# A change to a kernel

A Trainium2 kernel in raw Bass. Each change is traced through the code before it is run; then its result is given, and at the end why.

## The inputs

From the reference program:

~~~python
D_MODEL = 1024
BATCH = 1
SEQ = 256
DEPTH = 1
GRID_W = 64
HEAD_DIM = 64
N_Q_HEADS = 8
N_KV_HEADS = 2
Q_PER_KV = N_Q_HEADS // N_KV_HEADS
ATTN_WIDTH = N_Q_HEADS * HEAD_DIM
KV_WIDTH = N_KV_HEADS * HEAD_DIM
ROPE_THETA = 10000.0
Q_BLOCK = 128
HYENA_WIDTH = D_MODEL // 2
HYENA_ORDER = 2
SHORT_CONV = 3
FILTER_EMB = 33
FILTER_HIDDEN = 64
FAST_DECAY_PCT = 0.3
SLOW_DECAY_PCT = 1.5
DECAY_TARGET = 1e-2
N_BRANCHES = 2
IN_COLS = 3 * HYENA_WIDTH + ATTN_WIDTH + 2 * KV_WIDTH + N_BRANCHES * D_MODEL
N_EXPERTS = 32
TOP_K = 4
D_FF = D_MODEL
SWIGLU_LIMIT = 7.0
SWIGLU_ALPHA = 1.702
MOE_BLOCK = 256
EPS = 1e-6
kernel_name = "hybrid_hyena_gqa_axialrope_moe_encoder"
_drawn_inputs = setup_inputs
def setup_inputs(seed: int = 0) -> dict:
    key = jax.random.key(seed)
    ks = jax.random.split(key, 32)
    f32 = jnp.float32
    def nrm(k, shape, scale):
        return jax.random.normal(k, shape, f32) * scale
    Dp = DEPTH
    return {
        "x": jax.random.normal(ks[0], (BATCH, SEQ, D_MODEL), f32),
        "norm1_g": 1.0 + nrm(ks[1], (Dp, D_MODEL), 0.02),
        "w_in": nrm(ks[2], (Dp, D_MODEL, IN_COLS), D_MODEL ** -0.5),
        "conv_w": nrm(ks[3], (Dp, SHORT_CONV, 3 * HYENA_WIDTH), SHORT_CONV ** -0.5),
        "conv_b": nrm(ks[4], (Dp, 3 * HYENA_WIDTH), 0.02),
        "filt_w1": nrm(ks[5], (Dp, FILTER_EMB, FILTER_HIDDEN), FILTER_EMB ** -0.5),
        "filt_b1": nrm(ks[6], (Dp, FILTER_HIDDEN), 0.1),
        "filt_freq1": 1.0 + nrm(ks[7], (Dp, FILTER_HIDDEN), 0.05),
        "filt_w2": nrm(ks[8], (Dp, FILTER_HIDDEN, FILTER_HIDDEN), FILTER_HIDDEN ** -0.5),
        "filt_b2": nrm(ks[9], (Dp, FILTER_HIDDEN), 0.1),
        "filt_freq2": 1.0 + nrm(ks[10], (Dp, FILTER_HIDDEN), 0.05),
        "filt_w3": nrm(ks[11], (Dp, FILTER_HIDDEN, HYENA_ORDER * 2 * HYENA_WIDTH), FILTER_HIDDEN ** -0.5),
        "filt_b3": nrm(ks[12], (Dp, HYENA_ORDER * 2 * HYENA_WIDTH), 0.02),
        "hyena_d": nrm(ks[13], (Dp, HYENA_ORDER, HYENA_WIDTH), 0.5),
        "q_norm_g": 1.0 + nrm(ks[14], (Dp, HEAD_DIM), 0.02),
        "k_norm_g": 1.0 + nrm(ks[15], (Dp, HEAD_DIM), 0.02),
        "w_hyena_up": nrm(ks[16], (Dp, HYENA_WIDTH, D_MODEL), HYENA_WIDTH ** -0.5),
        "w_attn_up": nrm(ks[17], (Dp, ATTN_WIDTH, D_MODEL), ATTN_WIDTH ** -0.5),
        "w_out": nrm(ks[18], (Dp, D_MODEL, D_MODEL), D_MODEL ** -0.5),
        "norm2_g": 1.0 + nrm(ks[19], (Dp, D_MODEL), 0.02),
        "router_w": nrm(ks[20], (Dp, D_MODEL, N_EXPERTS), D_MODEL ** -0.5),
        "router_b": nrm(ks[21], (Dp, N_EXPERTS), 0.01),
        "expert_w1": nrm(ks[22], (Dp, N_EXPERTS, D_MODEL, 2 * D_FF), D_MODEL ** -0.5),
        "expert_b1": nrm(ks[23], (Dp, N_EXPERTS, 2 * D_FF), 0.02),
        "expert_w2": nrm(ks[24], (Dp, N_EXPERTS, D_FF, D_MODEL), D_FF ** -0.5),
        "expert_b2": nrm(ks[25], (Dp, N_EXPERTS, D_MODEL), 0.02),
    }
def setup_inputs(seed=0):
    import zlib
    import numpy as np
    out = dict(_drawn_inputs(seed))
    spreads = {}
    factors = {'conv_b': 3.158,
     'filt_freq1': 3.629,
     'filt_freq2': 12.937,
     'filt_b3': 13.785,
     'q_norm_g': 4.266,
     'k_norm_g': 4.262,
     'expert_b1': 5.161,
     'expert_b2': 5.931}
    for name, (base, spread) in spreads.items():
        noise = np.random.default_rng([zlib.crc32(name.encode()), seed]).standard_normal(out[name].shape)
        drawn = base * np.exp(spread * noise) if base else spread * noise
        out[name] = __import__('jax').numpy.asarray(drawn.astype(out[name].dtype))
    for name, factor in factors.items():
        out[name] = (out[name] * factor).astype(out[name].dtype)
    return out
~~~

## The kernel

This version passes the check below. Parts that the changes do not touch are left out, as marked.

~~~python
from contextlib import ExitStack
import numpy as np
import concourse.bass as bass
from concourse import mybir
from concourse.alu_op_type import AluOpType as ALU
ACT = mybir.ActivationFunctionType
AX = mybir.AxisListType
F32 = mybir.dt.float32
F32R = mybir.dt.float32r
BF16 = mybir.dt.bfloat16
I32 = mybir.dt.int32
U32 = mybir.dt.uint32
ds = bass.ds
P = 128
T = 256
TT = T // P
D = 1024
KD = D // P
HW = 512
NH, NKV, HD = 8, 2, 64
QPK = NH // NKV
NE, TOPK = 32, 4
FF = 1024
EPS = 1e-6
LIMIT, ALPHA = 7.0, 1.702
FEMB, FHID = 33, 64
NDFT = 2 * T - 1
SLOTS = 64
SLOT = 2048
NSLOT = 16
CHUNKS = 12
GROUP = 4
TURNS = NE // GROUP
NLIST = 32
NWIN = T // SLOTS
PI = 3.14159274
PI_IN = 3.1415925
PI2_A, PI2_B, PI2_C = 6.28125, 1.9340515136718750e-03, 1.2556659146e-06
C_ID, C_TRI, C_IOTA, C_WK = 0, 128, 256, 512
C_COS, C_SIN, C_IOL, C_E, C_BASE, C_ID4, C_ONE, C_IOE = 514, 578, 642, 674, 675, 676, 708, 836
C_FEAT = 868
C_COLS = C_FEAT + T
def tables():
# ... lines 44 to 53 left out
    col = np.tile(np.arange(64, dtype=np.float32), T // 64)
# ... lines 55 to 61 left out
    c[:, C_ID4:C_ID4 + NE] = np.tile(np.eye(NE), (P // NE, 1))
# ... lines 63 to 81 left out
GROUPS = (
# ... lines 83 to 99 left out
BANK = {g: n % 8 for n, g in enumerate(GROUPS)}
BANK |= {"wo00": 0, "wo01": 1, "wo10": 2, "th00": 4, "th01": 5, "wo11": 3, "th10": 6, "th11": 7,
         "lg": 4, "lt": 5, "rk": 6, "lp": 5, "ls": 4}
ORDER = list(BANK)
NTH = {g: sum(BANK[x] == BANK[g] for x in ORDER[:n + 1]) for n, g in enumerate(ORDER)}
UNITS = [("v0", "z1"), ("v1", "z3"), ("q0", "q0"), ("q1", "q1"), ("kv", "kv1"), ("x10", "z5"), ("x11", "z7"),
         ("x20", "z9"), ("x21", "z11")] + [(f"gh{i}", f"gh{i}") for i in range(4)] + [(f"ga{i}", f"ga{i}") for i in range(4)]
UNITS += [("hu0", "uh1"), ("hu1", "uh3"), ("au0", "ua1"), ("au1", "ua3")]
UNIT = {name: n for n, (name, _) in enumerate(UNITS)}
UNIT_RAW = (10, 11, 12) * 4 + (0, 1, 2, 10, 11) + (8, 9, 4, 5)
UNIT_HI, U_LO = (13, 14), 15
UP_HI = 3
U_HI = 10240
OUT_SLOTS = (10, 11, 12, 15)
def hybrid_block(nc, x, norm1_g, w_in, conv_w, conv_b, filt_w1, filt_b1, filt_freq1, filt_w2,
                 filt_b2, filt_freq2, filt_w3, filt_b3, hyena_d, q_norm_g, k_norm_g, w_hyena_up,
                 w_attn_up, w_out, norm2_g, router_w, router_b, expert_w1, expert_b1, expert_w2,
                 expert_b2, c_tab, c_dft, c_decay, out):
    with ExitStack() as ctx:
        def sb(name, shape, dt=F32):
            return ctx.enter_context(nc.sbuf_tensor(name, shape, dt))
        def sem(name):
            return ctx.enter_context(nc.semaphore(name))
        ps = ctx.enter_context(nc.psum_tensor("ps", [P, 8, 512], F32))
        ring_at = -(-nc.sbuf_base // 32) * 32
        ring = sb("ring", [P, NSLOT * SLOT])
        shared_at = -(-nc.sbuf_base // 32) * 32
        shared = sb("shared", [P, 14336])
        slotr = {s: nc.alloc_sbuf_tensor_at(f"slot{s}_parts", [P, SLOT], F32R, offset=ring_at + s * SLOT * 4)
                 for s in sorted({*UNIT_RAW, *UNIT_HI, U_LO, UP_HI})}
        restr = nc.alloc_sbuf_tensor_at("mixer_rests", [P, 2048], F32R, offset=shared_at + 12288 * 4)
        uparts = nc.alloc_sbuf_tensor_at("u_parts", [P, 2048], F32R, offset=shared_at + U_HI * 4)
        xh = sb("xh", [P, TT, D])
        tab = sb("tab", [P, C_FEAT])
        dft = sb("dft", [P, 4 * T])
        b1p = sb("b1p", [P, 2 * FF], BF16)
        selB = sb("selB", [P, 2, SLOTS], BF16)
# ... lines 137 to 154 left out
        olist = sb("olist", [1, 2 * NLIST + 8], I32)
        def ringw(slot, off, n, parts=P):
            return ring[0:parts, slot * SLOT + off:slot * SLOT + off + n]
        def sh(off, n, parts=P):
            return shared[0:parts, off:off + n]
# ... lines 160 to 201 left out
        ghy = sh(4096, 2048).rearrange("p (m t) -> p m t", m=8)
        gat = sh(6144, 2048).rearrange("p (m t) -> p m t", m=8)
        mT = sh(8192, 2048).rearrange("p (m t) -> p m t", m=8)
        uhi = uparts[:].rearrange("p (k t) -> p k t", k=8)
        ulo = slotr[U_LO][:].rearrange("p (k t) -> p k t", k=8)
        x2z = zz[8:12]
        x2hi, yhi = (slotr[UP_HI][:, 1024 * a:1024 * a + 1024].rearrange("p (k t) -> p k t", k=4) for a in range(2))
        x2lo, ylo = (restr[:, 1024 * a:1024 * a + 1024].rearrange("p (k t) -> p k t", k=4) for a in range(2))
        sq = [sh(4096 + 640 * t, 640) for t in range(2)]
        fsum = sh(8192, 2048).rearrange("p (t o n) -> p t o n", t=2, o=2)
        absf = sh(0, 4096).rearrange("p (t o d n) -> p t o d n", t=2, o=2, d=2)
        habs = sh(6144, 1024).rearrange("p (o n) -> p o n", o=2)
        rinv = sh(7168, 1024).rearrange("p (o n) -> p o n", o=2)
# ... lines 215 to 239 left out
        drained = [sem(f"bank_drained{b}") for b in range(8)]
        in_x = [sem(f"in_x{t}") for t in range(TT)]
        in_ident = sem("in_ident")
        in_tab = sem("in_tab")
        in_name = {n: sem("in_" + n) for n in
                   ("g1b", "feats", "rows", "fw1", "fw2", "fw3", "b3", "fvec", "decay", "dft", "dbc", "qkg", "b1", "rw", "rb", "g2b", "b2")}
        in_unit = [sem(f"in_unit{i}") for i in range(6)]
        in_out = [sem(f"in_w_out{i}") for i in range(4)]
        unit_hi, unit_lo = sem("unit_rounded"), [sem(f"unit_rest{i}") for i in range(2)]
        uhi_ready = sem("u_rounded")
        x2_hi, x2_lo = sem("hyena_out_rounded"), sem("hyena_out_rest")
        y_hi = sem("attention_out_rounded")
        q_left = sem("unit_q0_used")
        dve_step = sem("dve_step")
        pool_step = sem("pool_step")
        x_ss = sem("x_sumsq")
        x_std = sem("x_std")
        x_var = sem("x_var")
        u_ready = sem("u_ready")
# ... lines 259 to 300 left out
        out_ready, out_stored = sem("out_ready"), sem("out_stored")
        def wait_filled(eng, g):
            eng.wait_ge(filled[BANK[g]], NTH[g])
        def wait_drained(eng, g):
            eng.wait_ge(drained[BANK[g]], NTH[g])
        def drains(ins, g):
            ins.then_inc(drained[BANK[g]], 1)
        def unit_raw(n):
            return ringw(UNIT_RAW[n], 0, 2048)
        def unit_parts(n):
            return [slotr[s][:] for s in (UNIT_HI[n % 2], UNIT_RAW[n])]
        def wait_unit_used(eng, n):
            if UNITS[n][0] == "q0":
                eng.wait_ge(q_left, 1)
            else:
                wait_filled(eng, UNITS[n][1])
        def chunk_src(e, part):
            if part < 8:
                src = expert_w1[0, ds(e, 1), P * part:P * part + P, :]
                return src.rearrange("o p n -> (o p) n")
            m = part - 8
            src = expert_w2[0, ds(e, 1), 2 * P * m:2 * P * (m + 1), :]
            return src.rearrange("o (k p) n -> p (o k) n", k=2)
        def slot_dst(slot, part):
            dst = ring[:, slot * SLOT:(slot + 1) * SLOT]
            return dst if part < 8 else dst.rearrange("p (k n) -> p k n", k=2)
        def take_parts(eng, t):
            eng.wait_ge(hi_ready, t + 1)
            eng.tensor_tensor(resid[t], hn[:, t, :], parts[:, 0, t, :], ALU.subtract).then_inc(res_ready[t], 1)
            if t == 0:
                third_part(eng, t)
        def third_part(eng, t):
            eng.wait_ge(mid16_ready, t + 1)
            eng.tensor_tensor(parts[:, 2, t, :], resid[t], parts[:, 1, t, :], ALU.subtract).then_inc(lo_ready[t], 1)
            eng.wait_ge(lo_ready[t], 1)
        def rest_of_unit(eng, n):
            eng.wait_ge(unit_hi, n + 1)
            rounded, rest = unit_parts(n)
            eng.tensor_tensor(rest, unit_raw(n), rounded.bitcast(F32), ALU.subtract).then_inc(unit_lo[n % 2], 1)
        NCH = NE * CHUNKS
        block = ctx.enter_context(nc.Block())
        @block.sync
        def _(sp):
# ... lines 344 to 348 left out
            c_g = c_kv + 2 * NKV * HD
            cols = {"v": 0, "x1": HW, "x2": 2 * HW, "q": 3 * HW, "gh": c_g, "ga": c_g + D}
            def load_unit(n):
                name = UNITS[n][0]
                if UNIT_RAW[n] in UNIT_RAW[:n]:
                    wait_unit_used(sp, max(m for m in range(n) if UNIT_RAW[m] == UNIT_RAW[n]))
                done = in_unit[n % 6]
                if name[1] == "u":
                    half = slice(512 * int(name[2]), 512 * int(name[2]) + 512)
                    dst = unit_raw(n).rearrange("p (k n) -> p k n", k=4)
                    if name[0] == "h":
                        sp.dma_start(dst, w_hyena_up[0, :, half].rearrange("(k p) n -> p k n", p=P)).then_inc(done, 16)
                        return
                    for g in range(NKV):
                        sp.dma_start(dst[HD * g:HD * g + HD], w_attn_up[0, g * QPK * HD:(g + 1) * QPK * HD, half]
                                     .rearrange("(j c) n -> c j n", c=HD)).then_inc(done, 16)
                    return
                c = c_kv if name == "kv" else cols[name[:-1]] + 256 * int(name[-1])
                sp.dma_start(unit_raw(n).rearrange("p (k n) -> p k n", k=8),
                             w_in[0, :, c:c + 256].rearrange("(k p) n -> p k n", p=P)).then_inc(done, 16)
            def first(c):
                sp.dma_start(slot_dst(c, c % CHUNKS), chunk_src(c // CHUNKS, c % CHUNKS)).then_inc(ld[c], 16)
            def wait_used(e, before, part):
                if part == 7:
                    sp.wait_ge(h_full, e + 1)
                elif part == 11:
                    sp.wait_ge(y_full, e + 1)
                else:
                    sp.wait_ge(chunk_used, before + (part + 1 if part < 7 else part))
# ... lines 378 to 397 left out
                load_unit(n)
            first(7)
            for c, g in ((1, "ga0"), (2, "ga1")):
                wait_filled(sp, g)
                first(c)
            wait_filled(sp, "ga3")
            for i, slot in enumerate(OUT_SLOTS):
                sp.dma_start(ringw(slot, 0, 2048).rearrange("p (k n) -> p k n", k=2),
                             w_out[0, 256 * i:256 * i + 256, :].rearrange("(k p) n -> p k n", p=P)).then_inc(in_out[i], 16)
            sp.dma_start(rbias[0:NE, :], router_b[0].unsqueeze(1)).then_inc(in_name["rb"], 16)
            wait_filled(sp, "ib3")
            sp.dma_start(rw, router_w[0].rearrange("(k p) e -> p k e", p=P)).then_inc(in_name["rw"], 16)
            sp.wait_ge(spec_ready, 8)
            for i in range(3):
                sp.dma_start(b2raw[32 * i:32 * i + 32, :], expert_b2[0]).then_inc(in_name["b2"], 16)
            sp.dma_start(g2b, norm2_g.partition_broadcast(P)).then_inc(in_name["g2b"], 16)
            first(6)
            for c, g in ((8, "uh1"), (9, "uh3"), (4, "ua1"), (5, "ua3"), (3, "ua3"), (13, "ua3"), (14, "ua3")):
                wait_filled(sp, g)
                first(c)
            wait_filled(sp, "wo11")
            for c in (10, 11, 12, 15):
                first(c)
            with sp.Fori(0, TURNS - 1) as it:
                for c in range(GROUP * CHUNKS):
                    n = c + NSLOT
                    wait_used(it * GROUP + c // CHUNKS, it * (GROUP * 10) + 10 * (c // CHUNKS), c % CHUNKS)
                    sp.dma_start(slot_dst(n % NSLOT, n % CHUNKS),
# ... lines 426 to 445 left out
        def _(pe):
            def begin(g):
                if NTH[g] > 1:
                    pe.wait_ge(drained[BANK[g]], NTH[g] - 1)
                return ps[:, BANK[g], :]
            def end(mm, g):
                mm.then_inc(filled[BANK[g]], 1)
            def unit(name, k=KD):
                n = UNIT[name]
                pe.wait_ge(unit_lo[n % 2], n // 2 + 1)
                return [a.rearrange("p (k n) -> p k n", k=k) for a in unit_parts(n)]
# ... lines 457 to 476 left out
            def project_tile(w, i, out_):
                whi, wlo = (a[:, :, i * P:(i + 1) * P] for a in w)
                for k in range(KD):
                    if out_ is z0_bank and k % 2 == 0:
                        wait_drained(pe, f"uT{k // 2}")
                    pe.matmul(out_, wlo[:, k, :], uhi[:, k, :], start=(k == 0), stop=False)
                    pe.matmul(out_, whi[:, k, :], ulo[:, k, :], start=False, stop=False)
                    mm = pe.matmul(out_, whi[:, k, :], uhi[:, k, :], start=False, stop=(k == KD - 1))
                return mm
            def project_z(name, first):
                w = unit(name)
                for i in range(2):
                    g = f"z{first + i}"
                    end(project_tile(w, i, begin(g)[:, 0:T]), g)
            def project_gate(g):
                w = unit(g)
                bk = begin(g)
                for i in range(2):
                    mm = project_tile(w, i, bk[:, i * T:(i + 1) * T])
                end(mm, g)
            def project_rows(w, t, out_):
                whi, wlo = w
                tok = slice(t * P, (t + 1) * P)
                for k in range(KD):
                    pe.matmul(out_, uhi[:, k, tok], wlo[:, k, :], start=(k == 0), stop=False)
                    pe.matmul(out_, ulo[:, k, tok], whi[:, k, :], start=False, stop=False)
                    mm = pe.matmul(out_, uhi[:, k, tok], whi[:, k, :], start=False, stop=(k == KD - 1))
                return mm
# ... lines 505 to 538 left out
            def filter_spectrum(o):
                end(pe.matmul(begin(f"nrm{o}"), ones, habs[:, o, :], start=True, stop=True), f"nrm{o}")
                for k in range(2):
                    for r in range(2):
                        g = f"kf{o}{r}{k}"
                        bk = begin(g)
                        for t in range(2):
                            src = fsum[:, t, o, :] if r == 0 else hk[:, t, o, 1, :]
                            mm = pe.matmul(bk, basis[r][t][:, k * P:(k + 1) * P], src, start=(t == 0), stop=(t == 1))
                        end(mm, g)
# ... lines 549 to 552 left out
            def turn_z(groups, first):
                for i in range(4):
                    wait_drained(pe, f"z{first + i}")
                for t in range(2):
                    bk = begin(groups[t])
                    for i in range(4):
                        mm = pe.transpose(bk[:, i * P:(i + 1) * P], zz[first + i][:, t * P:(t + 1) * P], ident)
                    end(mm, groups[t])
            def forward(prefix, y):
                for k in range(2):
                    for r in range(2):
                        g = f"{prefix}{r}{k}"
                        bk = begin(g)
                        for t in range(2):
                            mm = pe.matmul(bk, basis[r][t][:, k * P:(k + 1) * P], y[:, t, :], start=(t == 0), stop=(t == 1))
                        end(mm, g)
# ... lines 569 to 607 left out
            def turn_probs(j, h):
                g = f"pt{j}{h}"
                pe.wait_ge(p_ready, 8)
                bk = begin(g)
                for s in range(2):
                    for t in range(2):
                        mm = pe.transpose(bk[:, s * T + t * P:s * T + (t + 1) * P],
                                          probs[:, t, h * QPK + j, s * P:(s + 1) * P], ident)
                end(mm, g)
            def attend(j):
                bk = begin(f"pv{j}")
                for h in range(2):
                    wait_drained(pe, f"pt{j}{h}")
                for s in range(2):
                    for h in range(2):
                        mm = pe.matmul(bk[h * HD:(h + 1) * HD, 0:T], vtok[:, s, h * HD:(h + 1) * HD],
                                       ptb[2 * (j % 2) + h][:, s, :], start=(s == 0), stop=(s == 1))
                end(mm, f"pv{j}")
# ... lines 626 to 640 left out
            def up(load, groups, src, ready):
                whi, wlo = unit(load, 4)
                shi, slo = src
                for i in range(2):
                    bk = begin(groups[i])
                    for s in range(2):
                        m, out_ = 2 * i + s, bk[:, s * T:(s + 1) * T]
                        for k in range(4):
                            if m == 0:
                                ready(k)
                            cols = slice(m * P, (m + 1) * P)
                            pe.matmul(out_, wlo[:, k, cols], shi[:, k, :], start=(k == 0), stop=False)
                            pe.matmul(out_, whi[:, k, cols], slo[:, k, :], start=False, stop=False)
                            mm = pe.matmul(out_, whi[:, k, cols], shi[:, k, :], start=False, stop=(k == 3))
                    end(mm, groups[i])
            for h in range(2):
                up(f"hu{h}", [f"uh{2 * h}", f"uh{2 * h + 1}"], (x2hi, x2lo), lambda k: pe.wait_ge(x2_lo, k + 1))
            for h in range(2):
                up(f"au{h}", [f"ua{2 * h}", f"ua{2 * h + 1}"], (yhi, ylo), lambda k: wait_drained(pe, f"pv{k}"))
            def project_out(t, h):
                g = f"wo{t}{h}"
                bk = begin(g)
                for k in range(KD):
                    if k % 2 == 0 and (t, h) == (0, 0):
                        wait_drained(pe, f"ua{k // 2}")
                        pe.wait_ge(in_out[k // 2], 16)
                    w = ringw(OUT_SLOTS[k // 2], 0, 2048).rearrange("p (k n) -> p k n", k=2)
                    mm = pe.matmul(bk, mT[:, k, t * P:(t + 1) * P], w[:, k % 2, h * 512:(h + 1) * 512],
                                   start=(k == 0), stop=(k == KD - 1))
                end(mm, g)
            def turn_hn(t):
                pe.wait_ge(hn_ready, t + 1)
                for i in range(2):
                    g = f"th{t}{i}"
                    bk = begin(g)
                    for k in range(4):
                        kk = 4 * i + k
                        mm = pe.transpose(bk[:, k * P:(k + 1) * P], hn[:, t, kk * P:(kk + 1) * P], ident)
                    end(mm, g)
            project_out(0, 0)
            project_out(0, 1)
            project_out(1, 0)
            turn_hn(0)
            project_out(1, 1)
            for g in ("wo00", "wo01", "wo10", "wo11"):
                wait_drained(pe, g)
            pe.wait_ge(b1_ready, 1)
            pe.wait_ge(pads_ready, 1)
            for b in range(4):
                mm = pe.matmul(ps[:, b, :], zlhs[:], b1p[:, 0:512], start=True, stop=False, skip_group_check=True)
# ... lines 691 to 719 left out
            def gather(buf, half, use, ready, bank=tbk):
                pe.wait_ge(sel_ready, ready)
                pe.wait_ge(t_free, use)
                for k in range(4):
                    kk = 4 * half + k
                    for t in range(2):
                        for a in range(3):
                            mm = pe.matmul(bank[:, k * P:(k + 1) * P], parts[:, a, t, kk * P:(kk + 1) * P],
                                           sel[:, t, :], start=(t == 0 and a == 0), stop=(t == 1 and a == 2))
                mm.then_inc(t_full, 1)
            def hidden(pos, c0, nth, count, selected, gathered, cols):
                pe.wait_ge(selb_ready, selected)
                pe.wait_ge(h_used, count)
# ... lines 733 to 738 left out
                for k in range(8):
                    slot = (c0 + k) % NSLOT
                    pe.wait_ge(ld[slot], nth[k])
                    w = ring[:, slot * SLOT:(slot + 1) * SLOT]
                    for b in range(2):
# ... lines 744 to 750 left out
            def turn_hidden(use, count):
                pe.wait_ge(hact_ready, count)
                pe.wait_ge(t_free, use)
                for i in range(4):
                    mm = pe.transpose(tbk[:, i * P:(i + 1) * P], hact[:, i // 2, (i % 2) * P:(i % 2 + 1) * P], ident)
                mm.then_inc(t_full, 1)
            def second(pos, odd, c0, nth, count, turned):
# ... lines 758 to 763 left out
                for m in range(4):
                    slot = (c0 + 8 + m) % NSLOT
                    pe.wait_ge(ld[slot], nth[8 + m])
                    w = ring[:, slot * SLOT:(slot + 1) * SLOT].rearrange("p (k n) -> p k n", k=2)
                    for kk in range(2):
# ... lines 769 to 779 left out
            def turn_gates(use, count):
                pe.wait_ge(selg_ready, count)
                pe.wait_ge(t_free, use)
                for w in range(2):
                    for t in range(2):
                        mm = pe.transpose(tbk[:, (2 * w + t) * P:(2 * w + t + 1) * P],
                                          selG[:, t, w * SLOTS:(w + 2) * SLOTS], ident)
                mm.then_inc(t_full, 1)
            def combine(ready, turned):
                pe.wait_ge(y_used, ready)
                pe.wait_ge(t_free, turned)
                for t in range(2):
                    for w in range(2):
                        pe.matmul(acc[t][w], gT[:, 2 * w + t, :], yab[:, w, :], start=False, stop=False,
                                  skip_group_check=True).then_inc(comb if t and w else added, 1)
            for t in range(2):
                pe.wait_ge(lo_ready[t], 1)
# ... lines 797 to 839 left out
            OU = 2 + 10 * TURNS + 1
            with pe.If(n_over > 0):
                with pe.Fori(0, n_over) as i:
# ... lines 843 to 851 left out
                    for t in range(2):
                        for w in range(2):
                            pe.matmul(acc[t][w], gT[w * 64:(w + 1) * 64, 2 * w + t, :],
                                      yab[w * 64:(w + 1) * 64, w, :], start=False, stop=False,
                                      skip_group_check=True).then_inc(comb if t and w else added, 1)
        @block.scalar
        def _(act):
            act.wait_ge(dve_step, 2)
            act.activation(mark[:, 4:5], mark[:, 5:6], ACT.Sqrt)
            for t in range(2):
                act.wait_ge(in_x[t], 16)
                act.activation(u[:, t, :], xh[:, t, :], ACT.Square, accum_out=stat[:, t:t + 1]).then_inc(x_ss, 1)
            act.wait_ge(x_var, 1)
            act.activation(stat[:, 4:6], stat[:, 2:4], ACT.Sqrt).then_inc(x_std, 1)
            def round_unit(n):
                act.wait_ge(in_unit[n % 6], 16 * (n // 6 + 1) + 16 * (UNITS[n][0][:2] == "au"))
                if n >= 2:
                    wait_unit_used(act, n - 2)
                act.copy(unit_parts(n)[0], unit_raw(n)).then_inc(unit_hi, 1)
            round_unit(0)
            for i in range(4):
                wait_filled(act, f"uT{i}")
                act.copy(uhi[:, 2 * i:2 * i + 2, :].rearrange("p k t -> p (k t)"), ps[:, BANK[f"uT{i}"], :]).then_inc(uhi_ready, 1)
            act.dma_start(fw3[0:FHID, :], filt_w3[0]).then_inc(in_name["fw3"], 16)
            act.dma_start(fw3[FHID:FHID + 1, :], filt_b3).then_inc(in_name["b3"], 16)
# ... lines 877 to 885 left out
            def scale_z(i):
                wait_drained(act, "vec")
                wait_filled(act, f"z{i}")
                act.activation(zz[i], ps[:, BANK[f"z{i}"], 0:T], ACT.Identity,
                               bias=vecT[:, 36 + i:37 + i], scale=vecT[:, 12 + i:13 + i]).then_inc(z_scaled, 1)
# ... lines 891 to 945 left out
            def open_gate(groups, dst, first, last):
                for i, g in enumerate(groups):
                    wait_filled(act, g)
                    if first + i <= last:
                        round_unit(first + i)
                    drains(act.activation(dst[:, 2 * i:2 * i + 2, :].rearrange("p m t -> p (m t)"), ps[:, BANK[g], :], ACT.Sigmoid), g)
            act.wait_ge(b1_ready, 1)
            open_gate([f"gh{i}" for i in range(4)], ghy, UNIT["gh2"], UNIT["ga1"])
            def take_probs(j):
                for h in range(2):
                    g = f"pt{j}{h}"
                    wait_filled(act, g)
                    drains(act.copy(ptb[2 * (j % 2) + h].rearrange("p s t -> p (s t)"), ps[:, BANK[g], :]), g)
            take_probs(0)
            take_probs(1)
            for j in range(4):
                wait_filled(act, f"pv{j}")
                act.copy(yhi[:, j, :], ps[:, BANK[f"pv{j}"], 0:T]).then_inc(y_hi, 1)
                if j + 2 < 4:
                    take_probs(j + 2)
            open_gate([f"ga{i}" for i in range(4)], gat, UNIT["ga2"], UNIT["hu1"])
            for i in range(4):
                wait_drained(act, f"ib{i}")
                act.copy(x2hi[:, i, :], x2z[i]).then_inc(x2_hi, 1)
            round_unit(UNIT["au0"])
            round_unit(UNIT["au1"])
            for t in range(2):
                for w in range(2):
                    wait_drained(act, f"wo{t}{w}")
                    act.activation(junk, xh[:, t, w * 512:(w + 1) * 512], ACT.Square,
                                   accum_out=stat[:, 48 + 2 * t + w:49 + 2 * t + w]).then_inc(h_ss, 1)
                    act.wait_ge(h_ss, 2 * t + w + 1)
                act.wait_ge(h_var, t + 1)
                act.activation(stat[:, 54 + t:55 + t], stat[:, 52 + t:53 + t], ACT.Sqrt).then_inc(h_std, 1)
                act.wait_ge(hn_ready, t + 1)
                if t == 0:
                    act.copy(parts[:, 0, t, :], hn[:, t, :]).then_inc(hi_ready, 1)
                wait_filled(act, f"th{t}0")
                drains(act.copy(hnT[:, 0:4, t * P:(t + 1) * P], ps[:, BANK[f"th{t}0"], :].rearrange("p (k t) -> p k t", k=4)), f"th{t}0")
                if t == 1:
                    act.copy(parts[:, 0, t, :], hn[:, t, :]).then_inc(hi_ready, 1)
                    wait_filled(act, "lg")
                    act.wait_ge(in_name["rb"], 16)
                    drains(act.activation(lgT, ps[:, BANK["lg"], 0:T], ACT.Identity, bias=rbias[:]), "lg")
                act.wait_ge(res_ready[t], 1)
                act.copy(parts[:, 1, t, :], resid[t]).then_inc(mid16_ready, 1)
            act.wait_ge(r_max, 1)
            act.activation(gate[:], gate[:], ACT.Exp).then_inc(r_exp, 1)
            def take_turn(dst, count, bank=7):
                act.wait_ge(t_full, count)
                act.copy(dst, ps[:, bank, :]).then_inc(t_free, 1)
            def gathered(buf, half):
                return xg[:, buf, 4 * half:4 * half + 4, :].rearrange("p k s -> p (k s)")
            gT_all = gT.rearrange("p w t -> p (w t)")
            hT_all = hT.rearrange("p f s -> p (f s)")
            def sigmoid(count):
                act.wait_ge(glu_ready, count)
                act.activation(sig, glu, ACT.Sigmoid, scale=ALPHA).then_inc(sig_ready, 1)
# ... lines 1004 to 1024 left out
        def _(v):
            steps = [0]
            def link(ins):
                steps[0] += 1
                ins.then_inc(dve_step, 1)
                v.wait_ge(dve_step, steps[0])
# ... lines 1031 to 1035 left out
            def filter_arg(g, b, count):
# ... lines 1037 to 1045 left out
                for part in (PI2_A, PI2_B, PI2_C):
                    link(v.scalar_tensor_tensor(farg, frnd, -part, farg, ALU.mult, ALU.add))
                v.tensor_scalar(farg, farg, PI_IN, -PI_IN, ALU.min, ALU.max).then_inc(f_arg, 1)
            v.wait_ge(x_ss, 2)
            v.tensor_scalar(stat[:, 2:4], stat[:, 0:2], 1.0 / D, EPS, ALU.mult, ALU.add).then_inc(x_var, 1)
# ... lines 1051 to 1069 left out
            def outer_taps(i):
                v.wait_ge(z_scaled, i + 1)
                zp = ps[:, BANK[f"z{i}"], 0:T]
                link(v.scalar_tensor_tensor(zz[i][:, 1:T], zp[:, 0:T - 1], vecT[:, i:i + 1], zz[i][:, 1:T], ALU.mult, ALU.add))
                drains(v.scalar_tensor_tensor(zz[i][:, 0:T - 1], zp[:, 1:T], vecT[:, 24 + i:25 + i], zz[i][:, 0:T - 1],
                                              ALU.mult, ALU.add), f"z{i}")
# ... lines 1076 to 1123 left out
            def rotate(src, heads, tables, dst):
# ... lines 1125 to 1134 left out
                done[0] += 1
                v.wait_ge(qk_ready, done[0])
            done = [0]
            v.wait_ge(in_name["dbc"], 32)
# ... lines 1139 to 1152 left out
            def rotate_tile(t):
                rotate(qn[t][:, 0:NH, :], NH, rope[:, t, 0:4, :], qr[t])
                rotate(qn[t][:, NH:NH + NKV, :], NKV, rope[:, t, 4:8, :], kr[t])
# ... lines 1156 to 1162 left out
            def filter_product(prefix, o):
                for k in range(2):
# ... lines 1165 to 1172 left out
                    drains(v.tensor_tensor(prod[:, 3, :], ys, kr_, ALU.mult), f"{prefix}1{k}")
                    v.tensor_tensor(spec[:, 0, k, :], prod[:, 0, :], prod[:, 1, :], ALU.subtract).then_inc(spec_ready, 1)
                    wait_drained(v, f"{prefix}1{k}")
                    v.tensor_tensor(spec[:, 1, k, :], prod[:, 2, :], prod[:, 3, :], ALU.add).then_inc(spec_ready, 1)
# ... lines 1177 to 1187 left out
            def normalise(n):
                t, j = n // 4, n % 4
                wait_drained(v, f"sc{t}{j}")
                link(v.reciprocal(smax[:, 32 + 2 * (n % 4):34 + 2 * (n % 4)], smax[:, 16 + 2 * n:18 + 2 * n]))
                pr = probs[:, t, j::QPK, :]
                rs = smax[:, 32 + 2 * (n % 4):34 + 2 * (n % 4)].unsqueeze(2).to_broadcast([P, 2, T])
                v.tensor_tensor(pr, pr, rs, ALU.mult).then_inc(p_ready, 1)
                v.wait_ge(p_ready, n + 1)
            for n in range(8):
                g = f"sc{n // 4}{n % 4}"
                wait_filled(v, g)
                v.tensor_reduce(smax[:, 2 * n:2 * n + 2], ps[:, BANK[g], :].rearrange("p (h s) -> p h s", h=2), AX.X,
                                ALU.max, negate=True).then_inc(mx_ready, 1)
                if n >= 1:
                    normalise(n - 1)
# ... lines 1203 to 1211 left out
            def rest_of_hyena(i):
                v.wait_ge(x2_hi, i + 1)
                v.tensor_tensor(x2lo[:, i, :], x2z[i], x2hi[:, i, :].bitcast(F32), ALU.subtract).then_inc(x2_lo, 1)
            for i in range(4):
                g = f"ib{i}"
# ... lines 1217 to 1224 left out
                wait_filled(v, g)
                wait_drained(v, f"gh{i}")
                drains(v.tensor_tensor(mT[:, 2 * i:2 * i + 2, :], ps[:, BANK[g], :].rearrange("p (m t) -> p m t", m=2),
                                       ghy[:, 2 * i:2 * i + 2, :], ALU.mult), g)
                if i % 2:
                    rest_of_unit(v, 19 + i // 2)
            for i in range(4):
                g = f"ua{i}"
                sl = slice(2 * i, 2 * i + 2)
                wait_filled(v, g)
                wait_drained(v, f"ga{i}")
                wait_drained(v, f"uh{i}")
                link(v.tensor_tensor(gat[:, sl, :], ps[:, BANK[g], :].rearrange("p (m t) -> p m t", m=2), gat[:, sl, :], ALU.mult))
                drains(v.tensor_tensor(mT[:, sl, :], mT[:, sl, :], gat[:, sl, :], ALU.add), g)
            for t in range(2):
                for w in range(2):
                    g = f"wo{t}{w}"
                    part = xh[:, t, w * 512:(w + 1) * 512]
                    wait_filled(v, g)
                    drains(v.tensor_tensor(part, ps[:, BANK[g], :], part, ALU.add), g)
                v.wait_ge(h_ss, 2 * t + 2)
# ... lines 1246 to 1260 left out
            link(ins)
            v.tensor_tensor(gate[:], logit[:], top8[:, :, 0:1].to_broadcast([P, TT, NE]), ALU.subtract).then_inc(r_max, 1)
            for t in range(2):
                ins = v.max_index(idx8[:, t, :], top8[:, t, :], logit[:, t, :])
# ... lines 1265 to 1292 left out
            def select(e, block, first=iota0):
                for t in range(2):
                    ins = v.tensor_scalar(sel[:, t, block * SLOTS:(block + 1) * SLOTS], first, rankm[:, t, ds(e, 1)], None, ALU.is_equal)
                return ins
            def select_gates(e, block, first=iota0):
                for t in range(2):
                    ins = v.tensor_scalar(selG[:, t, block * SLOTS:(block + 1) * SLOTS], first, rankm[:, t, ds(e, 1)],
                                          gate[:, t, ds(e, 1)], ALU.is_equal, ALU.mult)
                return ins
            def select_bias(pos_, e):
                v.tensor_scalar(selB[:, pos_, :], ones[:, 0:SLOTS], tab[:, ds(e + C_ID4, 1)], None, ALU.mult).then_inc(selb_ready, 1)
            def swiglu(count):
                v.wait_ge(h_full, count)
                hid = ps[:, 4:6, :]
                v.tensor_scalar(glu, hid[:, :, 0::2], LIMIT, None, ALU.min).then_inc(glu_ready, 1)
                v.tensor_scalar(lin, hid[:, :, 1::2], LIMIT, -LIMIT, ALU.min, ALU.max).then_inc(h_used, 1)
                v.wait_ge(glu_ready, count)
                v.wait_ge(h_used, count + 1)
                v.scalar_tensor_tensor(lin, lin, 1.0, glu, ALU.add, ALU.mult).then_inc(mid_ready, 1)
                v.wait_ge(mid_ready, count)
                v.wait_ge(sig_ready, count)
                v.tensor_tensor(hact, lin, sig, ALU.mult).then_inc(hact_ready, 1)
            def take_y(odd, count, combined):
                v.wait_ge(comb, combined)
                v.wait_ge(y_full, count)
                v.tensor_copy(yab[0:64, odd, :], ps[0:64, 6, :])
                v.tensor_copy(yab[64:P, 1 - odd, :], ps[64:P, 6, :]).then_inc(y_used, 1)
# ... lines 1320 to 1372 left out
        def _(pool):
            def link(ins, n):
                ins.then_inc(pool_step, 1)
                pool.wait_ge(pool_step, n)
            count = [0]
            def step(ins):
                count[0] += 1
                link(ins, count[0])
            def split(out_, raw, done):
                step(pool.memset(out_[96:P, :], 0.0))
                step(pool.tensor_copy(out_[0:96, :], raw))
                step(pool.tensor_tensor(raw, raw, out_[0:96, :], ALU.subtract))
                step(pool.tensor_copy(out_[32:64, :], raw[32:64, :]))
                step(pool.tensor_copy(out_[64:96, :], raw[64:96, :]))
                pool.tensor_tensor(out_[64:96, :], raw[64:96, :], out_[64:96, :], ALU.subtract).then_inc(done, 1)
                pool.wait_ge(done, 1)
# ... lines 1389 to 1404 left out
_INS = ["x", "norm1_g", "w_in", "conv_w", "conv_b", "filt_w1", "filt_b1", "filt_freq1", "filt_w2",
# ... lines 1406 to 1408 left out
def kernel(**inputs):
# ... lines 1410 to 1417 left out
    for name, value in named:
        a = _np.ascontiguousarray(value)
        arrays[f"in_{name}"] = a
        args.append(nc.dram_tensor(f"in_{name}", a.shape, _mybir.dt.from_np(a.dtype), kind="ExternalInput").ap())
    out = nc.dram_tensor("out_0", (1, T, D), F32, kind="ExternalOutput").ap()
# ... lines 1423 to 1426 left out
~~~

## The check

Each version is built for the chip and then run in the instruction-level simulator with its race detector on. The run must end, and the outputs must be finite and agree with the reference within bounds. A version can fail by a data race, a semaphore race, a deadlock, NaN or inf, wrong values, a read of memory that it has not written, or a refusal by the build. The simulator fills memory that was never written with NaN and refuses most reads of bytes that still belong to an earlier tile. The race detector takes semaphore waits and drains, with what follows from them, as order. Queue order serves between TensorE's matmuls and transposes, except in the row-tile case below; on another engine it does not order a compute instruction's write after an earlier compute instruction's read, whatever the distance. It also counts as data races, when nothing orders them, two engines on one PSUM bank and 32-partition quadrant, reads included; two matmuls from different row tiles of one tiling mode into one bank and quadrant; and two Pool instructions in which different Q7 cores both read or both write the same 16 partitions, the cores being counted from each operand's start partition. A wait on an engine's compute instruction covers its earlier compute instructions. Most reads of SBUF or PSUM bytes last written under another tensor's name are refused, padding included.

## Change 1, to the kernel above

~~~diff
--- before.py
+++ after.py
@@ -104,13 +104,12 @@
 NTH = {g: sum(BANK[x] == BANK[g] for x in ORDER[:n + 1]) for n, g in enumerate(ORDER)}
 UNITS = [("v0", "z1"), ("v1", "z3"), ("q0", "q0"), ("q1", "q1"), ("kv", "kv1"), ("x10", "z5"), ("x11", "z7"),
          ("x20", "z9"), ("x21", "z11")] + [(f"gh{i}", f"gh{i}") for i in range(4)] + [(f"ga{i}", f"ga{i}") for i in range(4)]
-UNITS += [("hu0", "uh1"), ("hu1", "uh3"), ("au0", "ua1"), ("au1", "ua3")]
+UNITS += [("hu0", "uh1"), ("hu1", "uh3"), ("au0", "ua1"), ("au1", "ua3")] + [(f"wo{i}", "wo11") for i in range(4)]
 UNIT = {name: n for n, (name, _) in enumerate(UNITS)}
-UNIT_RAW = (10, 11, 12) * 4 + (0, 1, 2, 10, 11) + (8, 9, 4, 5)
+UNIT_RAW = (10, 11, 12) * 4 + (0, 1, 2, 10, 11) + (8, 9, 4, 5) + (10, 11, 12, 15)
 UNIT_HI, U_LO = (13, 14), 15
 UP_HI = 3
 U_HI = 10240
-OUT_SLOTS = (10, 11, 12, 15)
 def hybrid_block(nc, x, norm1_g, w_in, conv_w, conv_b, filt_w1, filt_b1, filt_freq1, filt_w2,
                  filt_b2, filt_freq2, filt_w3, filt_b3, hyena_d, q_norm_g, k_norm_g, w_hyena_up,
                  w_attn_up, w_out, norm2_g, router_w, router_b, expert_w1, expert_b1, expert_w2,
@@ -127,6 +126,8 @@
         shared = sb("shared", [P, 14336])
         slotr = {s: nc.alloc_sbuf_tensor_at(f"slot{s}_parts", [P, SLOT], F32R, offset=ring_at + s * SLOT * 4)
                  for s in sorted({*UNIT_RAW, *UNIT_HI, U_LO, UP_HI})}
+        mhir = nc.alloc_sbuf_tensor_at("merged_parts", [P, 2048], F32R, offset=shared_at + 6144 * 4)
+        mlor = nc.alloc_sbuf_tensor_at("merged_rests", [P, 2048], F32R, offset=shared_at + 8192 * 4)
         restr = nc.alloc_sbuf_tensor_at("mixer_rests", [P, 2048], F32R, offset=shared_at + 12288 * 4)
         uparts = nc.alloc_sbuf_tensor_at("u_parts", [P, 2048], F32R, offset=shared_at + U_HI * 4)
         xh = sb("xh", [P, TT, D])
@@ -205,6 +206,8 @@
         uhi = uparts[:].rearrange("p (k t) -> p k t", k=8)
         ulo = slotr[U_LO][:].rearrange("p (k t) -> p k t", k=8)
         x2z = zz[8:12]
+        mhi = mhir[:].rearrange("p (m t) -> p m t", m=8)
+        mlo = mlor[:].rearrange("p (m t) -> p m t", m=8)
         x2hi, yhi = (slotr[UP_HI][:, 1024 * a:1024 * a + 1024].rearrange("p (k t) -> p k t", k=4) for a in range(2))
         x2lo, ylo = (restr[:, 1024 * a:1024 * a + 1024].rearrange("p (k t) -> p k t", k=4) for a in range(2))
         sq = [sh(4096 + 640 * t, 640) for t in range(2)]
@@ -244,11 +247,12 @@
         in_name = {n: sem("in_" + n) for n in
                    ("g1b", "feats", "rows", "fw1", "fw2", "fw3", "b3", "fvec", "decay", "dft", "dbc", "qkg", "b1", "rw", "rb", "g2b", "b2")}
         in_unit = [sem(f"in_unit{i}") for i in range(6)]
-        in_out = [sem(f"in_w_out{i}") for i in range(4)]
         unit_hi, unit_lo = sem("unit_rounded"), [sem(f"unit_rest{i}") for i in range(2)]
         uhi_ready = sem("u_rounded")
         x2_hi, x2_lo = sem("hyena_out_rounded"), sem("hyena_out_rest")
         y_hi = sem("attention_out_rounded")
+        m_hi, m_lo = sem("merged_rounded"), sem("merged_rest")
+        out_used = sem("unit_wo_used")
         q_left = sem("unit_q0_used")
         dve_step = sem("dve_step")
         pool_step = sem("pool_step")
@@ -312,6 +316,8 @@
         def wait_unit_used(eng, n):
             if UNITS[n][0] == "q0":
                 eng.wait_ge(q_left, 1)
+            elif UNITS[n][0] in ("wo0", "wo1", "wo2"):
+                eng.wait_ge(out_used, int(UNITS[n][0][2]) + 1)
             else:
                 wait_filled(eng, UNITS[n][1])
         def chunk_src(e, part):
@@ -353,6 +359,11 @@
                 if UNIT_RAW[n] in UNIT_RAW[:n]:
                     wait_unit_used(sp, max(m for m in range(n) if UNIT_RAW[m] == UNIT_RAW[n]))
                 done = in_unit[n % 6]
+                if name[:2] == "wo":
+                    i = int(name[2])
+                    sp.dma_start(unit_raw(n).rearrange("p (k n) -> p k n", k=2),
+                                 w_out[0, 256 * i:256 * i + 256, :].rearrange("(k p) n -> p k n", p=P)).then_inc(done, 16)
+                    return
                 if name[1] == "u":
                     half = slice(512 * int(name[2]), 512 * int(name[2]) + 512)
                     dst = unit_raw(n).rearrange("p (k n) -> p k n", k=4)
@@ -401,9 +412,8 @@
                 wait_filled(sp, g)
                 first(c)
             wait_filled(sp, "ga3")
-            for i, slot in enumerate(OUT_SLOTS):
-                sp.dma_start(ringw(slot, 0, 2048).rearrange("p (k n) -> p k n", k=2),
-                             w_out[0, 256 * i:256 * i + 256, :].rearrange("(k p) n -> p k n", p=P)).then_inc(in_out[i], 16)
+            for n in range(21, 25):
+                load_unit(n)
             sp.dma_start(rbias[0:NE, :], router_b[0].unsqueeze(1)).then_inc(in_name["rb"], 16)
             wait_filled(sp, "ib3")
             sp.dma_start(rw, router_w[0].rearrange("(k p) e -> p k e", p=P)).then_inc(in_name["rw"], 16)
@@ -412,11 +422,11 @@
                 sp.dma_start(b2raw[32 * i:32 * i + 32, :], expert_b2[0]).then_inc(in_name["b2"], 16)
             sp.dma_start(g2b, norm2_g.partition_broadcast(P)).then_inc(in_name["g2b"], 16)
             first(6)
-            for c, g in ((8, "uh1"), (9, "uh3"), (4, "ua1"), (5, "ua3"), (3, "ua3"), (13, "ua3"), (14, "ua3")):
+            for c, g in ((8, "uh1"), (9, "uh3"), (4, "ua1"), (5, "ua3"), (3, "ua3")):
                 wait_filled(sp, g)
                 first(c)
-            wait_filled(sp, "wo11")
-            for c in (10, 11, 12, 15):
+            for c in (10, 11, 12, 15, 13, 14):
+                wait_unit_used(sp, max(n for n in range(len(UNITS)) if c in (UNIT_RAW[n], UNIT_HI[n % 2])))
                 first(c)
             with sp.Fori(0, TURNS - 1) as it:
                 for c in range(GROUP * CHUNKS):
@@ -657,17 +667,21 @@
                 up(f"hu{h}", [f"uh{2 * h}", f"uh{2 * h + 1}"], (x2hi, x2lo), lambda k: pe.wait_ge(x2_lo, k + 1))
             for h in range(2):
                 up(f"au{h}", [f"ua{2 * h}", f"ua{2 * h + 1}"], (yhi, ylo), lambda k: wait_drained(pe, f"pv{k}"))
-            def project_out(t, h):
-                g = f"wo{t}{h}"
-                bk = begin(g)
-                for k in range(KD):
-                    if k % 2 == 0 and (t, h) == (0, 0):
-                        wait_drained(pe, f"ua{k // 2}")
-                        pe.wait_ge(in_out[k // 2], 16)
-                    w = ringw(OUT_SLOTS[k // 2], 0, 2048).rearrange("p (k n) -> p k n", k=2)
-                    mm = pe.matmul(bk, mT[:, k, t * P:(t + 1) * P], w[:, k % 2, h * 512:(h + 1) * 512],
-                                   start=(k == 0), stop=(k == KD - 1))
-                end(mm, g)
+            outs = {(t, h): begin(f"wo{t}{h}") for t in range(2) for h in range(2)}
+            for i in range(4):
+                whi, wlo = unit(f"wo{i}", 2)
+                pe.wait_ge(m_lo, i + 1)
+                for t in range(2):
+                    for h in range(2):
+                        for k in range(2):
+                            m, tok, cols = 2 * i + k, slice(t * P, (t + 1) * P), slice(h * 512, (h + 1) * 512)
+                            pe.matmul(outs[t, h], mhi[:, m, tok], wlo[:, k, cols], start=(m == 0), stop=False)
+                            pe.matmul(outs[t, h], mlo[:, m, tok], whi[:, k, cols], start=False, stop=False)
+                            mm = pe.matmul(outs[t, h], mhi[:, m, tok], whi[:, k, cols], start=False, stop=(m == 7))
+                        if i == 3:
+                            end(mm, f"wo{t}{h}")
+                if i < 3:
+                    mm.then_inc(out_used, 1)
             def turn_hn(t):
                 pe.wait_ge(hn_ready, t + 1)
                 for i in range(2):
@@ -677,11 +691,7 @@
                         kk = 4 * i + k
                         mm = pe.transpose(bk[:, k * P:(k + 1) * P], hn[:, t, kk * P:(kk + 1) * P], ident)
                     end(mm, g)
-            project_out(0, 0)
-            project_out(0, 1)
-            project_out(1, 0)
             turn_hn(0)
-            project_out(1, 1)
             for g in ("wo00", "wo01", "wo10", "wo11"):
                 wait_drained(pe, g)
             pe.wait_ge(b1_ready, 1)
@@ -969,6 +979,13 @@
                 act.copy(x2hi[:, i, :], x2z[i]).then_inc(x2_hi, 1)
             round_unit(UNIT["au0"])
             round_unit(UNIT["au1"])
+            for i in range(4):
+                wait_drained(act, f"ua{i}")
+                act.copy(mhi[:, 2 * i:2 * i + 2, :], mT[:, 2 * i:2 * i + 2, :]).then_inc(m_hi, 1)
+                if i % 2:
+                    round_unit(UNIT["wo0"] + i // 2)
+            round_unit(UNIT["wo2"])
+            round_unit(UNIT["wo3"])
             for t in range(2):
                 for w in range(2):
                     wait_drained(act, f"wo{t}{w}")
@@ -1228,6 +1245,10 @@
                                        ghy[:, 2 * i:2 * i + 2, :], ALU.mult), g)
                 if i % 2:
                     rest_of_unit(v, 19 + i // 2)
+            def rest_of_merged(i):
+                v.wait_ge(m_hi, i + 1)
+                sl = slice(2 * i, 2 * i + 2)
+                v.tensor_tensor(mlo[:, sl, :], mT[:, sl, :], mhi[:, sl, :].bitcast(F32), ALU.subtract).then_inc(m_lo, 1)
             for i in range(4):
                 g = f"ua{i}"
                 sl = slice(2 * i, 2 * i + 2)
@@ -1236,6 +1257,13 @@
                 wait_drained(v, f"uh{i}")
                 link(v.tensor_tensor(gat[:, sl, :], ps[:, BANK[g], :].rearrange("p (m t) -> p m t", m=2), gat[:, sl, :], ALU.mult))
                 drains(v.tensor_tensor(mT[:, sl, :], mT[:, sl, :], gat[:, sl, :], ALU.add), g)
+                if i >= 1:
+                    rest_of_merged(i - 1)
+                if i == 2:
+                    rest_of_unit(v, UNIT["wo0"])
+            rest_of_merged(3)
+            for n in range(UNIT["wo1"], UNIT["wo3"] + 1):
+                rest_of_unit(v, n)
             for t in range(2):
                 for w in range(2):
                     g = f"wo{t}{w}"
~~~

### Trace

**Step 1. Hunks in order.**
- `UNITS` gains wo0..wo3 (indices 21 to 24, used-group "wo11"). `UNIT_RAW` gains 10, 11, 12, 15. `OUT_SLOTS` goes.
- `mhir` and `mlor` (F32R) are placed at shared 6144 and 8192, over `gat` and `mT`. The views `mhi` and `mlo` follow.
- `in_out` goes. `m_hi`, `m_lo`, `out_used` arrive.
- `wait_unit_used` sends wo0..wo2 to `out_used`.
- `load_unit` gets a wo branch, which increments `in_unit[n % 6]`. SP calls it for 21..24 after `wait_filled(sp, "ga3")`.
- SP's chunk loads into slots 10, 11, 12, 15, 13, 14 get new waits.
- PE: `project_out` becomes four unit passes over banks 0 to 3, three matmuls per product. `turn_hn(0)` moves after all of them.
- ACT: copies into `mhi` and rounds of units 21..24.
- DVE: `rest_of_merged` and `rest_of_unit` for 21..24.

**Step 2. Overlays.** Is `gat` still needed when `mhi` lands on it? ACT does `wait_drained(act, f"ua{i}")`. That increment sits on the DVE add that reads `gat[:, sl, :]` last, and slice i of `mhi` covers exactly slice i of `gat`. `mlo[:, sl, :]` is written over `mT[:, sl, :]` by the instruction that reads it, element for element, after `m_hi` reaches i+1, so ACT's read of `mT` is complete. Names: `mT` is read as shared (DVE wrote it), `mhi` is written by ACT before DVE and PE read it, and `mlo` is written by DVE before PE reads it. These close. Whether `hn` or `junk` lies at 6144..8191 is on lines left out.

**Step 3. Slots for the raw loads.** Unit 21 takes slot 10; the last earlier user is 15 (ga2), so "ga2" is awaited. Unit 22 takes slot 11, previous 16 (ga3). Unit 23 takes slot 12, previous 11 (gh2). Unit 24 takes slot 15 with no earlier raw user, but `ulo` lived there; its last reader is a gate projection, and `wait_filled(sp, "ga3")` precedes the load. No overwrite is seen.

**Step 4. Rounded slots.** `UNIT_HI[n % 2]`: 21 and 23 use slot 14, 22 and 24 use slot 13. `round_unit(21)` awaits unit 19's "ua1", 22 awaits "ua3", 23 awaits `out_used` 1, 24 awaits `out_used` 2. Each is the last reader of that slot.

**Step 5. Deadlock across ACT, DVE, PE.** ACT i=1 needs drained ua1, then rounds 21 (`unit_hi` 22). DVE at i=2 does `rest_of_merged(1)` (m_hi 2) and `rest_of_unit(21)`, both supplied by ACT before it needs ua2's drain. ACT i=3 rounds 22, and DVE subtracts it after `rest_of_merged(3)`. PE wo0 needs `unit_lo[1]` at 11, `m_lo` at 1, and increments `out_used`; ACT then rounds 23, DVE subtracts, PE's wo2 pass waits `unit_lo[1]` at 12. Unit 24 needs `out_used` 2, after the wo1 pass, and `unit_lo[0]` at 13. No cycle.

**Step 6. PE accumulation.** Four groups are open, each in its own bank 0 to 3. `start=(m == 0)` is true only on the first matmul of each, with k=0 in pass 0. The Trainium skill's PSUM page confines a `first_mm` clear to the bank holding the output, so no group clears another. Stop falls at m=7. `end` increments filled for all four in pass 3. Moving `turn_hn(0)` later is harmless: it needs hn, whose DVE inputs need wo00 and wo01, and ACT and DVE wait for its results only after their rounds and rests of units 21 to 24.

**Step 7. Late SP chunks.** For c=10, n=21 (`out_used` 1); 11 gives 22 (2); 12 gives 23 (3); 15 and 13 give 24 ("wo11"); 14 gives 23 (3). The increment on the last matmul of a pass covers that pass's earlier reads.

**Step 8. `in_unit` counts.** Can a wait on `in_unit` be met by another unit's load? Final totals fit: 21 on sem 3 waits 64 (units 3, 9, 15, 21); 22 on sem 4 waits 64; 23 on sem 5 waits 64 (5, 11, 17, 23); 24 on sem 0 waits 80 (0, 6, 12, 18, 24). The au extra 16 falls on sems 1 and 2 only, unused by wo. The totals are right, so the remaining question is overlap within one semaphore.

For sems 3 and 4, the earlier unit is 15 or 16. SP waits filled "ga2" and "ga3", which PE reached through `unit_lo`, hence after ACT's wait for those loads. Ordered.

For sem 0, the earlier unit is 18 (hu1), loaded into slot 9. Its only printed waiter is `round_unit(18)`: `act.wait_ge(in_unit[n % 6], 16 * (n // 6 + 1) ...)`, 64 on `in_unit[0]`. It runs in `open_gate([f"ga{i}" ...], gat, UNIT["ga2"], UNIT["hu1"])` at i=3 (15+3), after `wait_filled(act, "ga3")`. SP, after the same "ga3", issues 21, 22, 23, 24; the waits inside (ga2, ga3, gh2) are already met, and 24 has none. So load 24's +16 on `in_unit[0]` and ACT's wait for 64 both start from "ga3" with nothing between them.

**Step 9. Consequence.** Before the wait, units 0, 6, 12 give 48. The missing 16 may come partly or wholly from load 24 while hu1 is still landing. The Trainium skill's DMA page warns of exactly this: two DMAs in flight on one semaphore let a wait pass early, and completion is not FIFO per issuing engine. Nothing printed on SP waits for hu1's completion, and neither does the PE path to ga3: ga3 needs only unit 16's rest.

Sem 5 has the same shape: unit 17 is rounded after "ga2" with a wait of 48, and load 23 needs "ga3" but not that round. A bank reuse on left-out lines might order this pair; it cannot order the sem 0 pair, as ACT's wait itself follows "ga3".

**Step 10. Did the removed code avoid this?** The `in_out` semaphores were separate, one per load, so loads after "ga3" touched no `in_unit`. Now the six-deep rotation is lapped by four loads whose issue does not follow the round of the unit six earlier.

**Step 11. Weighing.** Buffers, counts and the wait cycle hold on the printed lines. The placement of `hn` relative to 6144 stays unseen. The `in_unit[0]` overlap between loads 18 and 24 is unordered on every schedule and is met before any wo unit is consumed. The forecast is a semaphore race at `round_unit(18)`, or at `round_unit(17)` just ahead of it.

Verdict before the run: it fails with a semaphore race (chance of passing: 9 in 100).

### Result

The version failed with a semaphore race.

~~~text
SemaphoreRace: SP (I-135) increments semaphore 142:in_unit5 from 48 to 64 and is not ordered after Activation (I-3229)'s wait for it >= 48, which can be met by SP (I-118) (incremented it to 48) and also by this update: on hardware the wait may pass after either.
~~~

## Trying a fix

Steps 8 and 9 found it: I-135 is load 23 on `in_unit5`, I-118 load 17, I-3229 the wait of `round_unit(17)`. Load 24 repeats the slip against `round_unit(18)`. One SP wait for `unit_hi` 19 orders all four new loads behind both rounds.

~~~diff
--- before.py
+++ after.py
@@ -413,4 +413,5 @@
                 first(c)
             wait_filled(sp, "ga3")
+            sp.wait_ge(unit_hi, 19)
             for n in range(21, 25):
                 load_unit(n)
~~~

The nineteenth `unit_hi` increment is on the copy of unit 18, after ACT's waits for units 17 and 18, so loads 21 to 24 follow both. ACT reaches that copy from loads that SP issued earlier, so a new cycle is unlikely. The remaining risk is `hn` or `junk` lying over `mhi` on left-out lines, written once wo00 is drained while PE still reads for wo11. Chance of passing: 70 in 100.

The patched version passed the check.

The patched version passed, not run on a chip, so no clash of `hn` or `junk` with `mhi` showed. The wait for `unit_hi` 19 cures the race but adds more order than needed: loads 21 and 22 needed no new wait, and load 23 only one behind unit 17's, yet all three now also wait for unit 18's copy. The same wait covers load 24, which no run tested alone. That no cycle arises rested partly on left-out lines.

## Why change 1 failed

The deciding rule is the check's: among DMAs on one semaphore, an update that a wait does not count races when it is ordered neither after that wait nor after the increments that the wait counted. Before the change w_out had its own `in_out[i]`, one semaphore per load.

A chip can be harmed: the Trainium skill's DMA page warns that two DMAs in flight on one semaphore let a wait pass before the data has landed.

The trace in hindsight. The forecast was right. Step 8 decided it by pairing each wo load with the unit six earlier, and step 9 named the reported pair. Step 10 is false in "four loads whose issue does not follow the round of the unit six earlier": of the four, loads 21 and 22 follow the rounds of 15 and 16, as step 8 found, and 23 and 24 do not. Step 9's doubt about bank reuse on left-out lines is settled: the message finds no order for that pair. The pair ranked first, loads 18 and 24 on `in_unit[0]`, is not in the message; the patched version orders it with the same wait. Step 2 left the place of `hn` and `junk` to unseen lines; that the patched version passed speaks against a clash there.

To carry over. When loads are added to a rotation of DMA semaphores, check for each new load that its issue is ordered after the consumer's wait for the previous load on that semaphore, or after the increments which that wait counts; correct totals do not show this.
